# A change to a kernel

A Trainium2 kernel in raw Bass. Each change is traced through the code before it is run; then its result is given, and at the end why.

## The inputs

From the reference program:

~~~python
D_MODEL = 1024
BATCH = 1
SEQ = 512
DEPTH = 2
N_MIXERS = 2
EPS = 1e-6
LRU_WIDTH = 1280
LRU_BLOCKS = 10
LRU_BLOCK_W = LRU_WIDTH // LRU_BLOCKS
LRU_CONV = 4
LRU_C = 8.0
N_HEADS = 16
HEAD_DIM = 64
N_KV = 4
GROUP = N_HEADS // N_KV
N_BRANCH = 3
CMP_BLOCK = 32
CMP_STRIDE = 16
CMP_HIDDEN = 256
SEL_BLOCK = 64
N_SELECT = 8
WINDOW = 512
Q_BLOCK = 64
FORCED_BONUS = 1e4
NEG = -1e30
Q_COLS = N_HEADS * HEAD_DIM
KV_COLS = 2 * N_KV * HEAD_DIM
NSA_IN = Q_COLS + N_BRANCH * KV_COLS + N_BRANCH * N_HEADS
D_FF = 3072
FFN_CONV = 3
GRID_W = 64
Q_BLOCK_2 = 128
N_BRANCHES = 4
BRANCH_WIDTH = 256
A_Q_HEADS = 4
A_KV_HEADS = 2
A_HEAD_DIM = 64
ROPE_THETA = 10000.0
SSM_HEADS = 4
SSM_HEAD_DIM = 64
SSM_GROUPS = 2
SSM_STATE = 128
SSM_CONV = 5
SSM_CHUNK = 128
DIFF_HEADS = 4
DIFF_QK_DIM = 32
DIFF_V_DIM = 64
REL_BUCKETS = 32
REL_MAX_DIST = 128
SGU_GROUPS = 4
SGU_GROUP_DIM = 64
SGU_CHUNK = 128
N_EXPERTS = 16
EC_CAPACITY = 2
D_FF_EXPERT = 1024
PLE_DIM = 256
IN_WIDTH = sum(IN_SIZES)
def setup_inputs(seed=0):
    out = dict(first_inputs(seed))
    for name, value in second_inputs(seed + 1).items():
        if name != "x":
            out[name + "_2"] = value
    return out
def setup_inputs(seed=0):
    import zlib
    import numpy as np
    out = dict(_drawn_inputs(seed))
    spreads = {}
    factors = {'nsa_cmp_b1': 4.101,
     'g_qnorm_2': 8.0,
     'g_knorm_2': 8.0,
     'conv_b_2': 2.722,
     'd_skip_2': 4.017,
     'lambda_q2_2': 3.868,
     'lambda_k2_2': 5.006,
     'g_sgu_2': 2.762,
     'b_spatial_2': 2.82,
     'g_ple_2': 4.461}
    for name, (base, spread) in spreads.items():
        noise = np.random.default_rng([zlib.crc32(name.encode()), seed]).standard_normal(out[name].shape)
        drawn = base * np.exp(spread * noise) if base else spread * noise
        out[name] = __import__('jax').numpy.asarray(drawn.astype(out[name].dtype))
    for name, factor in factors.items():
        out[name] = (out[name] * factor).astype(out[name].dtype)
    return out
~~~

## The kernel

This version passes the check below. Parts that the changes do not touch are left out, as marked.

~~~python
from contextlib import ExitStack, contextmanager
import numpy as np
import concourse.bass as bass
from concourse import mybir
F32 = mybir.dt.float32
U32 = mybir.dt.uint32
F32R = mybir.dt.float32r
ALU = mybir.AluOpType
ACT = mybir.ActivationFunctionType
X = mybir.AxisListType.X
P = 128
TOK = 512
TT = TOK // P
D = 1024
KD = D // P
# ... lines 16 to 24 left out
HEADS, KV, GROUP, HD = 16, 4, 4, 64
CMP, STRIDE, CMP_HID = 32, 16, 256
N_CMP = (TOK - CMP) // STRIDE + 1
SC_W = 32
LAYERS = 2
# ... lines 30 to 34 left out
EXPERTS = 16
CAP = 2 * TOK // EXPERTS
SLOTS = EXPERTS * CAP
PLE = 256
# ... lines 39 to 45 stand in the diff
        ("lru_g", KD), ("lru_cw", LRU_N * LRU_K), ("lru_cb", LRU_N), ("gb0", LRU_N), ("gb1", LRU_N),
# ... lines 47 to 52 left out
    at, out = 0, {}
# ... lines 54 to 61 left out
def const_tables():
    p = np.arange(P)[:, None]
    eye = np.eye(P)
    tables = {
# ... lines 66 to 100 left out
    at, cols, parts = 0, {}, []
# ... lines 102 to 118 left out
    def __init__(self, source, first, slots, width, ring=None):
        self.ring = ring or list(range(first, first + slots))
        self.source, self.slots, self.width = source, len(self.ring), width
        self.units = source.shape[0]
        self.before = []
# ... lines 124 to 143 left out
def build(nc, io):
# ... lines 145 to 147 left out
    whole = ExitStack()
    rounded = {}
    def sbuf(name, shape, dt=F32, parts=False):
        if parts:
            with nc.sbuf_tensor(name + "_r", shape, F32R) as same:
                rounded[name] = same
        return whole.enter_context(nc.sbuf_tensor(name, shape, dt))
    XT = sbuf("XT", [P, KD, TOK])
    HT = sbuf("HT", [P, KD, TOK], parts=True)
    RING = sbuf("RING", [P, 8, SLOT_W], parts=True)
    AR = sbuf("AR", [P, 24 * TOK], parts=True)
# ... lines 159 to 165 stand in the diff
    CST = sbuf("CST", [P, n_const], parts=True)
    PAR = sbuf("PAR", [P, n_par])
    G12 = SM[:, 300:300 + KD]
    R4 = SM[:, 308:308 + TT]
    PS = whole.enter_context(nc.psum_tensor("PS", [P, 8, TOK], F32))
    def par(name, i=0, n=1):
        at, _ = pcol[name]
        return PAR[:, bass.ds(at + i, n)]
    def cst(name, a=0, n=None):
        at, w = ccol[name]
        n = w - a if n is None else n
        return CST[:, at + a:at + a + n]
    def ar(chunk, n=1):
        return AR[:, chunk * TOK:(chunk + n) * TOK]
    def wk(chunk, n=1):
        return WK[:, chunk * TOK:(chunk + n) * TOK]
    def extra(chunk, n=1):
        return EXTRA[:, chunk * TOK:(chunk + n) * TOK]
    def arc(chunk):
        return AR[:, bass.ds(chunk * TOK, TOK)]
    def bank(b, a=0, n=TOK):
# ... lines 187 to 193 stand in the diff
        old = last["sems"]
# ... lines 195 to 197 left out
            def _(pool):
                for x in old:
                    pool.sem_clear(x)
                pool.sem_inc(cleared, 1)
# ... lines 202 to 213 left out
        last.update(block=None, sems=sems, stack=stack)
# ... lines 215 to 217 left out
        def _(pe):
            pe.wait_ge(cleared, n)
        @block.scalar
        def _(act):
            act.wait_ge(cleared, n)
        @block.vector
        def _(dve):
            dve.wait_ge(cleared, n)
        @block.sync
        def _(sp):
            sp.wait_ge(cleared, n)
# ... lines 229 to 239 left out
            yield last["block"], dict(zip(names, sems))
# ... lines 241 to 250 left out
    def prefetch(sp, w, upto=None):
# ... lines 252 to 278 left out
    def defer_act(act, s, gain, highs, prev, first=0, end=KD):
# ... lines 280 to 312 left out
        add = lambda a, b: nc.vector.tensor_tensor(squares[a], squares[a], squares[b], ALU.add).then_inc(s[paired], 1)
# ... lines 314 to 323 left out
    def defer_inverse(dve, s, before, between, mean=None):
# ... lines 325 to 335 left out
        return bass.AP(tensor=rounded[ap.tensor.name], offset=ap.offset, ap=ap.ap)
    def high_part(out, x):
        return nc.scalar.activation(r(out), x, ACT.Copy)
# ... lines 339 to 344 left out
    def split_weights(pool, s, w, high, used, width=None):
# ... lines 346 to 361 left out
    def weight_high(act, s, w, u, j, trip, high, used, width=None):
# ... lines 363 to 367 left out
    def weight_low(dve, s, w, u, j, high, width=None):
# ... lines 369 to 372 left out
    def in_unit(w, j, b, high, xs, k0=0, ready=None):
# ... lines 374 to 380 left out
        for _ in range(n):
            nc.tensor.matmul(bank(b, 0, P), cst("ident"), cst("ident"), start=True, stop=True)
    def first_units(pe, s, high, low, banks, highs, lows, prev, split=None):
# ... lines 384 to 392 left out
        done = []
# ... lines 394 to 485 left out
    lru_in = Weights(io["lru_in"], 0, 6, SLOT_W)
    lru_out = Weights(io["lru_out"], 6, 4, D, [6, 7, 4, 5])
# ... lines 488 to 503 stand in the diff
    t1, t2 = SM[:, 48:48 + LRU_N], SM[:, 64:64 + LRU_N]
    WH = [wk(13, 2), wk(15, 2)]
    XH, XL = [wk(k) for k in range(KD)], [HT[:, k] for k in range(KD)]
    order = [u for p in range(LRU_N // 2) for u in (4 * p, 4 * p + 2, 4 * p + 1, 4 * p + 3)]
# ... lines 508 to 728 left out
                step = Steps(dve, s["dve_step"])
# ... lines 730 to 767 left out
                def conv(n):
                    j = n % 2
                    cw = lambda k: par("lru_cw", n * LRU_K + k)
                    if n >= 2:
                        dve.wait_ge(s["gates"], n - 1)
                    step(v.tensor_scalar(XC[j], XB[j][:, 0:TOK], cw(0), par("lru_cb", n), ALU.mult, ALU.add))
                    for k in range(1, LRU_K):
                        ins = v.scalar_tensor_tensor(out=XC[j], in0=XB[j][:, k:k + TOK], scalar=cw(k), in1=XC[j],
                                                     op0=ALU.mult, op1=ALU.add)
                        if k < LRU_K - 1:
                            step(ins)
                    ins.then_inc(s["conv"], 1)
# ... lines 780 to 849 left out
            def _(sp):
                for j in range(4):
                    prev.slot_free(sp, 4 + j)
                    prefetch(sp, ff_out[l], j + 1)
                stream(sp, w, s["used"])
                for j in range(4):
                    sp.wait_ge(s["used"], 2 * FF_N - 3 + j)
                    prefetch(sp, following, j + 1)
                out.sp(sp)
# ... lines 859 to 916 left out
                step = Steps(dve, s["dve_step"])
# ... lines 918 to 967 left out
        return sum(1 if x.bias is None else 2 for x in items[0:n + 1])
# ... lines 969 to 1066 left out
        at, _ = pcol["cmp_pos"]
        first = at + v * CMP + a * STRIDE
# ... lines 1069 to 1086 left out
            def _(sp):
                for j in range(4):
                    prev.slot_free(sp, 4 + j)
                    prefetch(sp, nsa_v, j + 1)
                sp.dma_start(WG, io["nsa_gate"]).then_inc(s["g_w"], 16)
                sp.dma_start(W2, io["nsa_w2"]).then_inc(s["w2"], 16)
                stream(sp, nsa_in, s["in_proj"])
                for j in range(4):
                    sp.wait_ge(s["in_proj"], 13 + j)
                    prefetch(sp, nsa_w1, j + 1)
                sp.wait_ge(s["w2"], 16)
# ... lines 1098 to 1130 left out
                def high(u):
                    w, j, trip = at(u)
                    weight_high(act, s, w, u, j, trip, WH, s["in_proj"])
# ... lines 1134 to 1155 left out
                def low(u):
                    w, j, _ = at(u)
                    weight_low(dve, s, w, u, j, WH)
# ... lines 1159 to 1201 left out
        def _(sp):
            prefetch(sp, nsa_w1)
            sp.dma_start(HOT, io["hot"]).then_inc(s["hot"], 16)
            stream(sp, nsa_w1, s["used"])
            prefetch(sp, nsa_out)
            sp.wait_ge(s["rows_out"], 2)
            sp.dma_start(rows_dram, BIAS_ROWS).then_inc(s["rows_stored"], 16)
            sp.wait_ge(s["rows_stored"], 16)
        @block.vector
        def _(dve):
            for part in range(16):
                block_part(1, part).then_inc(s["blocks"], 1)
            nc.vector.tensor_tensor(G12, par("mix_g", 0, KD), par("final1_g", 0, KD), ALU.mult).then_inc(s["gain"], 1)
            nc.vector.memset(HID, 0.0).then_inc(s["padded"], 1)
            dve.wait_ge(s["used"], 4)
            nc.vector.memset(VC, 0.0).then_inc(s["padded"], 1)
            dve.wait_ge(s["k_in"], 1)
            for q in range(2):
                nc.vector.tensor_copy(KC[64 * q:64 * q + 64],
                                      bank(q, 0, 2 * SC_W)[64 * q:64 * q + 64].rearrange("p (h c) -> p h c", h=2)
                                      ).then_inc(s["k_out"], 1)
            dve.wait_ge(s["padded"], 2)
            for t in range(TT):
                dve.wait_ge(s["v_in"], t + 1)
                rows = slice(SC_W * t, SC_W * (t + 1))
                nc.vector.tensor_copy(VC[rows, t], bank(2, 0, KV * HD)[rows]).then_inc(s["v_out"], 1)
# ... lines 1228 to 1296 left out
    def sparse_attention():
        with stage("scored maxed exped weighed turned copied summed_v o_copied dve_step spread" + OUT) as (block, s):
# ... lines 1299 to 1308 left out
            def _(sp):
                sp.dma_start(spread_dram, everywhere).then_inc(s["spread"], 16)
                prefetch(sp, ff_in[1])
                out.sp(sp)
                sp.wait_ge(s["spread"], 16)
# ... lines 1314 to 1420 left out
            def _(dve):
                v = nc.vector
                step = Steps(dve, s["dve_step"])
# ... lines 1424 to 1440 left out
                def weigh(n):
                    c, compressed, t, br = place(n)
                    dve.wait_ge(s["exped"], counted(n))
                    if compressed:
                        first = 2 * GROUP * (c // GROUP) + c % GROUP
# ... lines 1446 to 1471 left out
    ple_dram = nc.dram_tensor("ple_products", (P, 6 * TOK), F32, kind="Internal").ap()
# ... lines 1473 to 1476 left out
        return sp.dma_start(SUM_ROWS[h], bass.AP(tensor=sums_dram.tensor, offset=h * TOK, ap=[[0, P], [12 * TOK, 2], [1, TOK]]))
    AQ, AK, CQ, CK, SZ, SX, SBm, SCm, DU = 0, 2, 3, 5, 7, 9, 11, 13, 15
# ... lines 1479 to 1482 left out
    LAM = SM[:, 104:108]
# ... lines 1484 to 1497 left out
    def mix_project(l, prev):
        w = mix_in[l]
        UNITS = len(MIX)
        lam_init = 0.8 - 0.6 * float(np.exp(-0.3 * l))
# ... lines 1502 to 1510 left out
        KI, SQ_KQ = wk(14), [wk(14), wk(15), ar(6)]
        KQ = [AK, AQ, AQ + 1]
        E8, T8, U8, DA = (SM[:, 128 + 32 * n:160 + 32 * n] for n in range(4))
        DL, STEPS, A8 = SM[:, 64:96], SM[:, 0:64], SM[:, 256:264]
        by_head = lambda x: x.rearrange("p (t r) -> p t r", t=TT)
        by_tile = lambda x: x.rearrange("p (t c) -> p t c", t=TT)
# ... lines 1517 to 1525 stand in the diff
                prev.slot_free(sp, 4)
                prev.slot_free(sp, 7)
                if l:
                    at, _ = ccol["cos"]
                    sp.dma_start(PLE_FIRST, io["const"][:, at:at + D]).then_inc(s["tables"], 16)
                sp.dma_start(WDT, io["mix_dt"][l]).then_inc(s["dt_w"], 16)
# ... lines 1532 to 1548 left out
            def _(pe):
                xs = list(zip(XH, XL))
                def project(n):
                    pe.wait_ge(s["w_split"], n + 1)
                    if n >= 4:
                        if n - 4 in by_act:
                            pe.wait_ge(s["kq_free"], n - 4 - unit["k"] + 1)
                        else:
                            pe.wait_ge(s["free"], freed(n - 4))
                    for k in range(KD):
                        at = slice(k * P, (k + 1) * P)
                        mm = three(bank(n % 4), WH[n % 3][:, at], slot(w, n % 4)[:, at], XH[k], XL[k], k == 0, k == KD - 1)
                    mm.then_inc(s["in_proj"], 1)
# ... lines 1562 to 1594 left out
                pe.wait_ge(s["lam_in"], 1)
                pe.wait_ge(s["mean"], 1)
                nc.tensor.matmul(bank(6, 0, 2), cst("ones")[0:DIFF_D], LAM[0:DIFF_D, 0:2], start=True, stop=True).then_inc(s["lam_sum"], 1)
# ... lines 1598 to 1609 stand in the diff
                        mm = nc.tensor.transpose(bank(7, (d * TT + t) * 8, 8), rows[:, t * P:(t + 1) * P], cst("ident")[0:8, 0:8])
                mm.then_inc(s["steps_t"], 1)
# ... lines 1612 to 1623 stand in the diff
                turn_kq(2, 5)
                pe.wait_ge(s["x_scaled"], 2)
                pe.wait_ge(s["kq_squared"], 3)
# ... lines 1627 to 1659 left out
                pe.wait_ge(s["v_out"], 2)
                turn_values(3, 4)
                project(17)
                pe.wait_ge(s["done"], 1)
# ... lines 1664 to 1669 stand in the diff
                    arrived(act, w, u % 4, u // 4)
                    if u >= 3:
                        act.wait_ge(s["in_proj"], u - 2)
                    high_part(WH[u % 3], slot(w, u % 4)).then_inc(s["w_high"], 1)
                def silu(i):
                    act.wait_ge(s["conv"], i + 1)
                    nc.scalar.activation(ar(SX + i), ar(SX + i), ACT.Silu, bias=par("ssm_cb", l * 6 + i)).then_inc(s["silu"], 1)
                def evict_kq(i):
                    n = unit["k"] + i
                    act.wait_ge(s["in_proj"], n + 1)
                    nc.scalar.activation(SQ_KQ[i], bank(n % 4), ACT.Square).then_inc(s["kq_squared"], 1)
                    nc.scalar.activation(ar(KQ[i]), bank(n % 4), ACT.Copy, scale=par("q_g" if i else "k_g", l)).then_inc(s["kq_free"], 1)
# ... lines 1682 to 1690 left out
                    nc.scalar.activation(VM[:, :, col:col + P], by_tile(bank(at)), ACT.Copy).then_inc(s["v_out"], 1)
# ... lines 1692 to 1710 left out
                if not l:
                    nc.scalar.activation(R1, R1, ACT.Sqrt).then_inc(s["root1"], 1)
                nc.scalar.preload_act_table(ACT.Silu)
                high(5)
# ... lines 1715 to 1733 stand in the diff
                nc.scalar.activation(KI, KI, ACT.Sqrt).then_inc(s["k_root"], 1)
# ... lines 1735 to 1738 left out
                act.wait_ge(s["q_mean"], 1)
# ... lines 1740 to 1761 left out
# ... lines 1762 to 1768 stand in the diff
                step = Steps(dve, s["dve_step"])
                def low(u):
                    dve.wait_ge(s["w_high"], u + 1)
                    low_part(slot(w, u % 4), slot(w, u % 4), WH[u % 3]).then_inc(s["w_split"], 1)
# ... lines 1773 to 1780 left out
                def conv(i):
                    cw = lambda k: par("ssm_cw", (l * 6 + i) * SSM_K + k)
                    x, out, mid = CT[i % 2], ar(SX + i), SSM_K // 2
                    dve.wait_ge(s["free"], i + 1)
                    step(v.tensor_scalar(out, x, cw(mid), None, ALU.mult))
                    for k in (0, 1, 3, 4):
                        by = k - mid
                        to, of = (slice(-by, TOK), slice(0, TOK + by)) if by < 0 else (slice(0, TOK - by), slice(by, TOK))
                        ins = v.scalar_tensor_tensor(out=out[:, to], in0=x[:, of], scalar=cw(k), in1=out[:, to],
                                                     op0=ALU.mult, op1=ALU.add)
                        if k < SSM_K - 1:
                            step(ins)
                    ins.then_inc(s["conv"], 1)
# ... lines 1794 to 1797 left out
                    v.tensor_tensor(ROT, bank(at), cst("sin"), ALU.mult).then_inc(s["sin"], 1)
# ... lines 1799 to 1802 left out
                v.tensor_tensor(LAM[0:DIFF_D, 0:2], lam[:, :, 0], lam[:, :, 1], ALU.mult).then_inc(s["lam_in"], 1)
# ... lines 1804 to 1816 left out
                def x_normed(k):
# ... lines 1818 to 1851 left out
                dve.wait_ge(s["conv"], 2)
# ... lines 1853 to 1855 left out
                bias = par("dt_bt", 8 * l, 8).unsqueeze(1).to_broadcast([P, TT, 8])
                step(v.tensor_tensor(by_head(DL), by_head(bank(5, 0, 32)), bias, ALU.add))
# ... lines 1858 to 1898 stand in the diff
                        dt = SCS[:, 2, :, 4 * d + 2 * c:4 * d + 2 * c + 2].unsqueeze(3).to_broadcast([P, TT, 2, 64])
                        v.tensor_tensor(heads(out[:, :, c * P:(c + 1) * P]), heads(by_tile(bank(6 + c))), dt,
                                        ALU.mult).then_inc(s["x_scaled"], 1)
# ... lines 1902 to 1907 left out
                dve.wait_ge(s["q_summed"], 1)
                v.tensor_copy(SM[:, 272:288], bank(6, 0, 16)).then_inc(s["q_mean"], 1)
                evict("u0", ar(DU))
                low(14)
# ... lines 1912 to 1918 stand in the diff
                dve.wait_ge(s["g_squares"], TT)
                v.tensor_scalar(SM[:, 112:116], SM[:, 112:116], 1.0 / BW, EPS, ALU.mult, ALU.add).then_inc(s["g_mean"], 1)
                dve.wait_ge(s["g_root"], 1)
                v.reciprocal(SM[:, 116:120], SM[:, 112:116]).then_inc(s["g_inverse"], 1)
                dve.wait_ge(s["g_inverse"], 1)
# ... lines 1924 to 1938 left out
                    v.tensor_tensor(wk(BR + 6 + c), ar(DU + c), bank(5 + c), ALU.mult).then_inc(s["done"], 1)
# ... lines 1940 to 1988 left out
    def mixers(l):
# ... lines 1990 to 2037 left out
            def _(sp):
                for h in (2, 3):
                    load_sums(sp, h).then_inc(s[f"rows{h}"], 16)
                sp.dma_start(BIAS, skewed).then_inc(s["bias"], 16)
                prefetch(sp, branch[l])
                for h in (2, 3):
                    sp.wait_ge(s[f"rows{h}"], 16)
                sp.wait_ge(s["bias"], 16)
            @block.tensor
            def _(pe):
                products(s, 0)
                products(s, 1)
                for n in range(CUT):
                    scan_pe(pe, s, n)
            @block.scalar
            def _(act):
                for n in range(CUT):
                    scan_act(act, s, n)
            @block.vector
            def _(dve):
                for n in range(CUT):
                    scan_dve(dve, s, n)
                    if n in (3, 5):
                        dve.wait_ge(s[f"rows{2 + n // 4}"], 16)
                        mask(2 + n // 4, s["masked"])
        scanned = s
        ROOTS, RH = SM[:, 308:312 + 4 * TT], SM[:, 312:312 + 4 * TT].rearrange("p (t c h) -> p t c h", t=TT, c=2)
        lam_init = 0.8 - 0.6 * float(np.exp(-0.3 * l))
# ... lines 2066 to 2073 left out
        with stage("gated squared summed mean spread inverse root normed o_out dve_step merge_step gates_in gates free o_scaled"
# ... lines 2075 to 2079 left out
            def _(sp):
# ... lines 2081 to 2086 stand in the diff
                    prefetch(sp, mix_out[l], 3 + j)
                prefetch(sp, mix_out[l])
                load_router(l)(sp)
                for used, slots in AHEAD_SLOTS:
                    if used:
                        sp.wait_ge(s["o_used"], used)
# ... lines 2093 to 2234 left out
                step = Steps(dve, s["dve_step"])
# ... lines 2236 to 2313 left out
                    dve.wait_ge(s["o_scaled"], KD)
# ... lines 2315 to 2350 stand in the diff
    HN_HIGH = OWN[:, :].rearrange("p (t c) -> p t c", t=TT)
    SV = SM[:, 0:16].rearrange("p (a c) -> p a c", a=2)
    PLACES = SM[:, 344:344 + TT * EXPERTS].rearrange("p (t e) -> p t e", t=TT)
    AFID = SM[:, 256:256 + TT * (EXPERTS + 1)].rearrange("p (t e) -> p t e", t=TT)
    router_in = whole.enter_context(nc.semaphore("router_in"))
    ple_filled = whole.enter_context(nc.semaphore("ple_first_filled"))
# ... lines 2357 to 2363 stand in the diff
    PLE_LAST, PT_LAST = ar(22), ar(20, 2)
# ... lines 2365 to 2371 stand in the diff
        out = HOTS[parity].rearrange("p t (e c) -> p t e c", e=2)
        places = PLACES[:, :, bass.ds(i * 2, 2)].unsqueeze(3).to_broadcast([P, TT, 2, CAP])
# ... lines 2374 to 2384 left out
    def route(l, prev):
# ... lines 2386 to 2390 left out
        KEPT = [wk(2), wk(3), wk(16), wk(17)]
# ... lines 2392 to 2398 left out
        with stage("gpsimd_done ple_in ple_out squared sums_in lt_out folded mean root shifted act_exp aff_ready aff_t "
                   "tok_t tok_out picked marks_in marked dve_step") as (block, s):
# ... lines 2401 to 2417 stand in the diff
                router = WR[:, :].rearrange("p (k e) -> p k e", k=KD)
                weight = par("moe_g", l * KD, KD).unsqueeze(2).to_broadcast([P, KD, QUAD])
                nc.gpsimd.tensor_tensor(router, router, weight, ALU.mult).then_inc(s["gpsimd_done"], 1)
                for k in range(KD):
                    prev.x_ready(pool, k)
                    nc.gpsimd.tensor_scalar(HT[:, k], XT[:, k], par("moe_g", l * KD + k), None, ALU.mult).then_inc(s["gpsimd_done"], 1)
                nc.gpsimd.tensor_scalar(TRI, cst("after"), 0.0, None, ALU.is_ge).then_inc(s["gpsimd_done"], 1)
# ... lines 2425 to 2487 left out
            def _(act):
# ... lines 2489 to 2496 left out
                nc.scalar.activation(R4, R4, ACT.Sqrt).then_inc(s["root"], 1)
# ... lines 2498 to 2506 stand in the diff
                    act.wait_ge(s["tok_t"], n + 1)
                    nc.scalar.activation(HN[:, n // 2, (n % 2) * TOK:(n % 2 + 1) * TOK], bank(2 + n % 4), ACT.Copy,
# ... lines 2509 to 2516 left out
                step = Steps(dve, s["dve_step"])
# ... lines 2518 to 2544 left out
    def experts(l):
        PAIRS = EXPERTS // 2
# ... lines 2547 to 2563 left out
            return (6, 7, 2, 3, 4, 5, 6, 7)[k]
# ... lines 2565 to 2578 stand in the diff
                def second_tokens(k):
# ... lines 2580 to 2643 left out
                def pair(i):
                    first, final = i == 0, i == PAIRS - 1
# ... lines 2646 to 2703 left out
            def _(act):
                def taken(group):
                    act.wait_ge(s["x_in"], 2 + group)
                    k = group % 2 * 4
                    both = PS[:, 0:2].rearrange("p b (k e c) -> p (b k) e c", k=2, e=2)
                    for e in range(2):
                        nc.scalar.activation(XE[e][:, k:k + 4], both[:, :, e], ACT.Copy).then_inc(s["x_out"], 1)
                def pair(i):
# ... lines 2712 to 2714 left out
                    nc.scalar.activation(SG, PS[:, 0:2], ACT.Silu).then_inc(s["silu"], 1)
                    if gathers:
                        taken(i - 1)
                    for half in range(2):
                        act.wait_ge(s["turned"], 2 * i + half + 1)
                        nc.scalar.activation(HI[:, 4 * half:4 * half + 4].rearrange("p k c -> p (k c)"), bank(6 + half),
# ... lines 2721 to 2740 stand in the diff
                for i in range(PAIRS):
                    pair(i)
            @block.vector
            def _(dve):
# ... lines 2745 to 2754 left out
                def pair(i):
                    first, final = i == 0, i == PAIRS - 1
                    if not first:
                        y_low(i - 1)
                    if first:
# ... lines 2760 to 2766 stand in the diff
                    if not first:
                        add_back(i - 1)
                    dve.wait_ge(s["silu"], i + 1)
                    dve.wait_ge(s["used"], i * UN + 2 * KD)
# ... lines 2771 to 2798 left out
    def embed(l, prev):
# ... lines 2800 to 2808 left out
        with stage("products_in gates_in scaled_in gates free added last_squared last_paired n_high n_low n_x_high "
# ... lines 2810 to 2852 left out
            def _(sp):
                sp.wait_ge(prev.s["used"], ALL - 7)
                sp.wait_ge(ple_filled, PLE_SIGNALS * (l + 1))
                sp.dma_start(extra(0, 4), ple_dram[:, 0:4 * TOK]).then_inc(s["products_in"], 16)
                if l + 1 < LAYERS:
                    prefetch(sp, mix_in[l + 1])
                sp.wait_ge(prev.s["used"], ALL - 2)
                sp.dma_start(ar(18, 2), ple_dram[:, 4 * TOK:PLE_EARLY * TOK]).then_inc(s["products_in"], 16)
                sp.dma_start(PT_LAST, io["pT"][l]).then_inc(s["products_in"], 16)
                sp.dma_start(PLE_LAST.rearrange("p (c m) -> p c m", c=2),
                             io["ple_p"][l].rearrange("p (c m) -> p c m", c=2)[:, :, PLE_EARLY * P:D]).then_inc(s["products_in"], 16)
                stream(sp, w, s["gates_in"])
                if end:
                    for n, (t, half) in enumerate(PARTS):
                        sp.wait_ge(s["dve_out" if n % 2 else "act_out"], n // 2 + 1)
                        sp.dma_start(io["out"][t * P:(t + 1) * P, half * TOK:(half + 1) * TOK], HT[:, n]).then_inc(s["stored"], 16)
# ... lines 2869 to 3015 left out
def lay_out(a):
# ... lines 3017 to 3031 left out
        at, w = cols[name]
# ... lines 3033 to 3089 left out
    moe = np.empty((LAYERS, EXPERTS // 2, 3, KD, P, 2, D), np.float32)
    for at, name in enumerate(("w_exp_gate_2", "w_exp_up_2")):
# ... lines 3092 to 3098 stand in the diff
    put("ssm_cw", a["conv_w_2"].reshape(LAYERS, SSM_K, 6, P).transpose(3, 0, 2, 1).reshape(P, -1))
# ... lines 3100 to 3123 left out
def kernel(**inputs):
# ... lines 3125 to 3128 left out
    io = {name: nc.dram_tensor(name, a.shape, mybir.dt.from_np(a.dtype), kind="ExternalInput").ap()
          for name, a in arrays.items()}
    io["out"] = nc.dram_tensor("out", (TOK, D), F32, kind="ExternalOutput").ap()
# ... lines 3132 to 3134 left out
~~~

## The check

Each version is built for the chip and then run in the instruction-level simulator with its race detector on. The run must end, and the outputs must be finite and agree with the reference within bounds. A version can fail by a data race, a semaphore race, a deadlock, NaN or inf, wrong values, a read of memory that it has not written, or a refusal by the build. The simulator fills memory that was never written with NaN and refuses most reads of bytes that still belong to an earlier tile.

## Change 1, to the kernel above

~~~diff
--- before.py
+++ after.py
@@ -39,7 +39,9 @@
 QUAD = 32
 SLOT_W = 10 * P
 MOE_W = 2 * D
-MOE_R = 16
+MOE_R = 19
+FIRST_ONCE, TURNING = 2, 16
+DOUBLES = (0, 2, 6, 8, 10, 12, 14)
 SPAN = TOK + 3 * P
 def param_columns():
     widths = [
@@ -159,7 +161,7 @@
     WK = sbuf("WK", [P, 20 * TOK], parts=True)
     EARLY = 3
     EXTRA = sbuf("EXTRA", [P, EARLY * MOE_W], parts=True)
-    OWN = sbuf("OWN", [P, TT * D], parts=True)
+    OWN = sbuf("OWN", [P, 2 * MOE_W], parts=True)
     R1 = sbuf("R1", [P, TOK])[:, :]
     SM = sbuf("SM", [P, 464])
     WR = sbuf("WR", [P, KD * QUAD])
@@ -187,7 +189,7 @@
         return PS[:, b, a:a + n]
     filled = [whole.enter_context(nc.semaphore(f"slot{k}_filled")) for k in range(8)]
     fills = [0] * 8
-    moe_filled = [whole.enter_context(nc.semaphore(f"expert_slot{k}_filled")) for k in range(MOE_R)]
+    moe_filled = {k: whole.enter_context(nc.semaphore(f"expert_slot{k}_filled")) for k in range(MOE_R) if k - 1 not in DOUBLES}
     cleared = whole.enter_context(nc.semaphore("cleared"))
     last = {"sems": None, "stack": None, "n": 0, "block": None, "clears": 0}
     def clear_old(block):
@@ -488,16 +490,21 @@
     ff_in = [Weights(io["ff_in"][l], 0, 4, D) for l in range(2)]
     ff_out = [Weights(io["ff_out"][l], 4, 4, D) for l in range(2)]
     def log1p_exp_neg(step, out, e, tmp, tmp2):
-        v = nc.vector
-        step(v.tensor_scalar(tmp, e, 2.0, None, ALU.add))
-        step(v.reciprocal(tmp, tmp))
+        step(nc.vector.tensor_scalar(tmp, e, 2.0, None, ALU.add))
+        step(nc.vector.reciprocal(tmp, tmp))
+        log1p_series(step, out, e, tmp, tmp2, nc.vector)
+    def log1p_series(step, out, e, tmp, tmp2, v):
         step(v.tensor_tensor(tmp, tmp, e, ALU.mult))
         step(v.tensor_tensor(tmp2, tmp, tmp, ALU.mult))
         step(v.tensor_scalar(out, tmp2, 1.0 / 15, 1.0 / 13, ALU.mult, ALU.add))
         for c in (11, 9, 7, 5, 3, 1):
             step(v.tensor_tensor(out, out, tmp2, ALU.mult))
             step(v.tensor_scalar(out, out, 1.0 / c, None, ALU.add))
-        step(v.scalar_tensor_tensor(out=out, in0=out, scalar=2.0, in1=tmp, op0=ALU.mult, op1=ALU.mult))
+        if v is nc.gpsimd:
+            step(v.tensor_scalar(out, out, 2.0, None, ALU.mult))
+            step(v.tensor_tensor(out, out, tmp, ALU.mult))
+        else:
+            step(v.scalar_tensor_tensor(out=out, in0=out, scalar=2.0, in1=tmp, op0=ALU.mult, op1=ALU.mult))
     XB = [WK[:, 10 * TOK + j * 516:10 * TOK + j * 516 + TOK + LRU_K - 1] for j in range(2)]
     XC, RG, IG, SS, AA, YB = ([ar(10 + 2 * q + j) for j in range(2)] for q in range(6))
     decay, ndecay, e_neg = SM[:, 0:LRU_N], SM[:, 16:16 + LRU_N], SM[:, 32:32 + LRU_N]
@@ -1517,9 +1524,9 @@
         by_act = {unit["k"], unit["q0"], unit["q1"]}
         freed = lambda n: sum(m not in by_act for m in range(n + 1))
         sems = ("in_proj free kq_free dt_w dt_high dt_low dt_in dt_rows dt_turned da_ready da_turned e_ready a_ready e_out sums steps_t "
-                "steps_out conv silu x_t x_scaled kq_squared k_summed k_mean k_root kq_turned sin k_ready q_summed q_mean q_root rq "
-                "v_turned v_out ws bs u_gelu g_squares g_mean g_root g_inverse g_normed mixed done gate_z lam_in lam_sum lam_exp "
-                "lam_ready dve_step tables x_normed masked squared1 paired1 summed1 root1 sums_kept sums_spread")
+                "steps_out conv silu x_t x_scaled kq_squared k_summed k_mean k_root kq_turned sin kq_scaled q_summed q_mean q_root "
+                "v_turned v_out ws bs u_gelu g_squares g_mean g_root g_inverse g_normed mixed done lam_in lam_sum lam_exp "
+                "lam_ready dve_step pool_step dt_shared tables x_normed masked squared1 paired1 summed1 root1 sums_kept sums_spread")
         with stage(sems + DEFER) as (block, s):
             @block.sync
             def _(sp):
@@ -1598,12 +1605,14 @@
                 project(4)
                 project(5)
                 project(6)
+                project(7)
+                project(8)
                 pe.wait_ge(s["da_ready"], 1)
                 pe.wait_ge(s["lam_exp"], 1)
                 for t in range(TT):
                     mm = nc.tensor.transpose(bank(6, t * P, P)[0:8], DA[:, t * 8:(t + 1) * 8], cst("ident"))
                 mm.then_inc(s["da_turned"], 1)
-                project(7)
+                project(9)
                 pe.wait_ge(s["sums"], 2)
                 for d, rows in enumerate((FS, BS)):
                     for t in range(TT):
@@ -1612,12 +1621,10 @@
                 pe.wait_ge(s["kq_squared"], 1)
                 nc.tensor.matmul(bank(4), cst("mean64"), SQ_KQ[0], start=True, stop=True).then_inc(s["k_summed"], 1)
                 turn_kq(0, 5)
-                project(8)
                 turn_x(0)
+                project(10)
                 pe.wait_ge(s["steps_out"], 1)
                 turn_x(1)
-                project(9)
-                project(10)
                 pe.wait_ge(s["k_mean"], 1)
                 turn_kq(1, 4)
                 pe.wait_ge(s["sin"], 1)
@@ -1664,6 +1671,16 @@
                 turn_values(4, 5)
                 for n in range(18, UNITS):
                     project(n)
+            @block.gpsimd
+            def _(pool):
+                step = Steps(pool, s["pool_step"])
+                pool.wait_ge(s["dt_shared"], 1)
+                log1p_series(step, DA, E8, T8, U8, nc.gpsimd)
+                step(nc.gpsimd.tensor_tensor(DL, DL, DA, ALU.add))
+                pool.wait_ge(s["a_ready"], 1)
+                rate = A8.unsqueeze(1).to_broadcast([P, TT, 8])
+                step(nc.gpsimd.tensor_tensor(by_head(DA), by_head(DL), rate, ALU.mult))
+                nc.gpsimd.tensor_scalar(DA, DA, -1.0, None, ALU.mult).then_inc(s["da_ready"], 1)
             @block.scalar
             def _(act):
                 def high(u):
@@ -1715,19 +1732,19 @@
                 silu(0)
                 high(6)
                 silu(1)
+                high(7)
                 silu(2)
                 nc.scalar.activation(A8, par("a_logt", 8 * l, 8), ACT.Exp).then_inc(s["a_ready"], 1)
                 act.wait_ge(s["e_ready"], 1)
                 nc.scalar.activation(E8, E8, ACT.Exp).then_inc(s["e_out"], 1)
                 act.wait_ge(s["lam_sum"], 1)
                 nc.scalar.activation(LAM[:, 0:2], bank(6, 0, 2), ACT.Exp).then_inc(s["lam_exp"], 1)
-                high(7)
                 high(8)
+                evict_kq(0)
                 silu(3)
-                evict_kq(0)
                 high(9)
+                evict_kq(1)
                 silu(4)
-                evict_kq(1)
                 high(10)
                 silu(5)
                 act.wait_ge(s["k_mean"], 1)
@@ -1762,7 +1779,7 @@
                 high(21)
                 for c in range(2):
                     act.wait_ge(s["free"], freed(unit["z0"] + c))
-                    nc.scalar.activation(ar(SZ + c), ar(SZ + c), ACT.Silu).then_inc(s["gate_z"], 1)
+                    nc.scalar.activation(ar(SZ + c), ar(SZ + c), ACT.Silu)
             @block.vector
             def _(dve):
                 v = nc.vector
@@ -1858,41 +1875,38 @@
                 step(v.tensor_scalar(T8, DL, -1.0, None, ALU.mult))
                 v.tensor_tensor(E8, DL, T8, ALU.min).then_inc(s["e_ready"], 1)
                 step(v.tensor_scalar(DL, DL, 0.0, None, ALU.max))
+                low(7)
                 dve.wait_ge(s["e_out"], 1)
-                log1p_exp_neg(step, DA, E8, T8, U8)
-                step(v.tensor_tensor(DL, DL, DA, ALU.add))
-                dve.wait_ge(s["a_ready"], 1)
-                rate = A8.unsqueeze(1).to_broadcast([P, TT, 8])
-                step(v.tensor_tensor(by_head(DA), by_head(DL), rate, ALU.mult))
-                v.tensor_scalar(DA, DA, -1.0, None, ALU.mult).then_inc(s["da_ready"], 1)
-                dve.wait_ge(s["lam_exp"], 1)
-                step(v.tensor_tensor(LAM[:, 2:3], LAM[:, 0:1], LAM[:, 1:2], ALU.subtract))
-                v.tensor_scalar(LAM[:, 3:4], LAM[:, 2:3], -1.0, -lam_init, ALU.mult, ALU.add).then_inc(s["lam_ready"], 1)
-                low(7)
+                step(v.tensor_scalar(T8, E8, 2.0, None, ALU.add))
+                v.reciprocal(T8, T8).then_inc(s["dt_shared"], 1)
+                low(8)
                 dve.wait_ge(s["conv"], 3)
                 evict("c0", CT[0])
                 conv(3)
-                low(8)
+                low(9)
                 dve.wait_ge(s["conv"], 4)
                 evict("c1", CT[1])
+                conv(4)
                 dve.wait_ge(s["da_turned"], 1)
                 ones = cst("ones")[0:8, 0:1].to_broadcast([8, TOK])
                 v.tensor_tensor_scan(FS, ones, bank(6)[0:8], 0.0, ALU.mult, ALU.add).then_inc(s["sums"], 1)
                 v.tensor_tensor_scan(BS[:, ::-1], ones, bank(6)[0:8][:, ::-1], 0.0, ALU.mult, ALU.add).then_inc(s["sums"], 1)
-                conv(4)
-                low(9)
+                dve.wait_ge(s["lam_exp"], 1)
+                step(v.tensor_tensor(LAM[:, 2:3], LAM[:, 0:1], LAM[:, 1:2], ALU.subtract))
+                v.tensor_scalar(LAM[:, 3:4], LAM[:, 2:3], -1.0, -lam_init, ALU.mult, ALU.add).then_inc(s["lam_ready"], 1)
+                low(10)
                 conv(5)
                 dve.wait_ge(s["steps_t"], 1)
                 v.tensor_scalar(STEPS, bank(7, 0, 64), -1.0, None, ALU.mult).then_inc(s["steps_out"], 1)
                 dve.wait_ge(s["k_summed"], 1)
                 v.scalar_tensor_tensor(out=KI, in0=VAR, scalar=EPS, in1=bank(4), op0=ALU.mult, op1=ALU.add).then_inc(s["k_mean"], 1)
-                low(10)
                 rotate(0, 5)
                 dve.wait_ge(s["k_root"], 1)
                 step(v.reciprocal(KI, KI))
-                v.tensor_tensor(ar(AK), ar(AK), KI, ALU.mult).then_inc(s["k_ready"], 1)
+                v.tensor_tensor(ar(AK), ar(AK), KI, ALU.mult).then_inc(s["kq_scaled"], 1)
                 low(11)
                 heads = lambda x: x.rearrange("p t (h c) -> p t h c", h=2)
+                dve.wait_ge(s["da_ready"], 1)
                 for c in range(2):
                     dve.wait_ge(s["x_t"], c + 1)
                     for d, out in enumerate((XF, XB)):
@@ -1912,7 +1926,7 @@
                 x_normed(0)
                 dve.wait_ge(s["q_root"], 1)
                 step(v.reciprocal(SM[:, 272:288], SM[:, 272:288]))
-                v.tensor_scalar(SM[:, 272:288], SM[:, 272:288], HD ** -0.5, None, ALU.mult).then_inc(s["rq"], 1)
+                v.tensor_scalar(SM[:, 272:288], SM[:, 272:288], HD ** -0.5, None, ALU.mult).then_inc(s["kq_scaled"], 1)
                 evict("u1", ar(DU + 1))
                 low(15)
                 x_normed(1)
@@ -2081,6 +2095,7 @@
                 sp.wait_ge(s["masked"], 4)
                 sp.wait_ge(s["scan_exped"], exps(len(SCAN) - 1))
                 prefetch(sp, mix_out[l], 2)
+                moe_load(sp, l, 0)
                 stream(sp, w, s["gates_in"])
                 for j in range(4):
                     sp.wait_ge(s["gates_in"], KD * NB - 3 + j)
@@ -2315,36 +2330,59 @@
         return out
     RING_FLAT = RING.rearrange("p a n -> p (a n)")
     RING_AT = (2, 3, 4, 0, 1)
-    FIRST_PIECES = 15
+    OWN_SLOTS, EARLY_SLOTS, FIRST_PIECES = 2, 2 + EARLY, 17
+    def moe_home(u):
+        return u if u < MOE_R else FIRST_ONCE + (u - MOE_R) % TURNING
+    def moe_turn(u):
+        return 0 if u < MOE_R else 1 + (u - MOE_R) // TURNING
+    def moe_turns(j):
+        return 1 + (len(range(j - FIRST_ONCE, ALL - MOE_R, TURNING)) if FIRST_ONCE <= j < FIRST_ONCE + TURNING else 0)
+    def moe_former(u):
+        return u - (TURNING if moe_turn(u) > 1 else MOE_R - FIRST_ONCE)
     def moe_slot(u):
-        j = u % MOE_R
-        if j < EARLY:
+        j = moe_home(u)
+        if j < OWN_SLOTS:
+            return OWN[:, j * MOE_W:(j + 1) * MOE_W]
+        if j < EARLY_SLOTS:
+            j -= OWN_SLOTS
             return EXTRA[:, j * MOE_W:(j + 1) * MOE_W]
-        if j < 8:
-            j = RING_AT[j - EARLY]
+        if j < 10:
+            j = RING_AT[j - EARLY_SLOTS]
             return RING_FLAT[:, j * MOE_W:(j + 1) * MOE_W]
-        if j < 14:
-            return ar(4 * (j - 8), 4)
+        if j < 16:
+            return ar(4 * (j - 10), 4)
         return wk(4, 4)
-    IN_PIECES = {15: [(cst("dist", 0, 2 * TOK), 0), (R1, 2), (wk(19), 3)]}
+    IN_PIECES = {17: [(cst("dist", 0, 2 * TOK), 0), (R1, 2), (wk(19), 3)],
+                 18: [(wk(2, 2), 0), (HT[:, 6:8].rearrange("p a t -> p (a t)"), 2)]}
     def moe_piece(u, n):
-        if u % MOE_R < FIRST_PIECES:
+        if moe_home(u) < FIRST_PIECES:
             return moe_slot(u)[:, n * TOK:(n + 1) * TOK]
-        to, at = [x for x in IN_PIECES[u % MOE_R] if x[1] <= n][-1]
+        to, at = [x for x in IN_PIECES[moe_home(u)] if x[1] <= n][-1]
         return to[:, (n - at) * TOK:(n - at + 1) * TOK]
+    def moe_group(u):
+        return u - 1 if moe_home(u) - 1 in DOUBLES else u
+    def moe_source(l, u, n):
+        at = u * P * MOE_W
+        return io["moe"][l, at:at + n * P * MOE_W].rearrange("(p w) -> p w", p=P)
     def moe_load(sp, l, u):
-        if u % MOE_R < FIRST_PIECES:
-            sp.dma_start(moe_slot(u), io["moe"][l, u]).then_inc(moe_filled[u % MOE_R], 16)
+        j = moe_home(u)
+        if j in DOUBLES and u < ALL - 1:
+            first = moe_slot(u)
+            both = bass.AP(tensor=first.tensor, offset=first.offset, ap=[list(first.ap[0]), [1, 2 * MOE_W]])
+            sp.dma_start(both, moe_source(l, u, 2)).then_inc(moe_filled[j], 16)
+        elif j < FIRST_PIECES:
+            sp.dma_start(moe_slot(u), moe_source(l, u, 1)).then_inc(moe_filled[j], 16)
         else:
-            for n in range(len(IN_PIECES[u % MOE_R])):
+            for n in range(len(IN_PIECES[j])):
                 moe_load_piece(sp, l, u, n)
     def moe_load_piece(sp, l, u, n):
-        to, at = IN_PIECES[u % MOE_R][n]
-        sp.dma_start(to, io["moe"][l, u][:, at * TOK:at * TOK + to.shape[1]]).then_inc(moe_filled[u % MOE_R], 16)
+        to, at = IN_PIECES[moe_home(u)][n]
+        sp.dma_start(to, moe_source(l, u, 1)[:, at * TOK:at * TOK + to.shape[1]]).then_inc(moe_filled[moe_home(u)], 16)
     def moe_arrived(pe, l, u):
-        j = u % MOE_R
+        u = moe_group(u)
+        j = moe_home(u)
         each = 16 * (len(IN_PIECES[j]) if j >= FIRST_PIECES else 1)
-        pe.wait_ge(moe_filled[j], each * (l * len(range(j, ALL, MOE_R)) + u // MOE_R + 1))
+        pe.wait_ge(moe_filled[j], each * (l * moe_turns(j) + moe_turn(u) + 1))
     HOTS = [wk(b).rearrange("p (t c) -> p t c", t=TT) for b in range(2)]
     HOTS_OF_TWO = [wk(2 * b, 2).rearrange("p (t c) -> p t c", t=TT) for b in range(2)]
     HN = wk(8, 8).rearrange("p (t c) -> p t c", t=TT)
@@ -2357,7 +2395,7 @@
     PLE_FIRST = cst("cos", 0, D)
     UN = 3 * KD
     ALL = EXPERTS // 2 * UN
-    AHEAD_SLOTS = [(0, (10, 11)), (4, (8, 6)), (6, (7, 3)), (7, (4,))]
+    AHEAD_SLOTS = [(0, (12,)), (6, (8, 5))]
     PLE_P, PT_ = ar(16, 4), ar(20, 2)
     PLE_EARLY = 6
     PLE_SIGNALS = 16 * (PLE_EARLY + 3)
@@ -2365,7 +2403,7 @@
     def load_router(l):
         def load(sp):
             sp.dma_start(WR[:, :], io["router"][l]).then_inc(router_in, 16)
-            for u in range(EARLY):
+            for u in (2, 4):
                 moe_load(sp, l, u)
         return load
     def hot_places(i, parity):
@@ -2401,17 +2439,12 @@
             @block.sync
             def _(sp):
                 sp.wait_ge(prev.s["o_banked"], KD)
-                for u in (5, 9):
+                for u in (6, 10):
                     moe_load(sp, l, u)
                 moe_load_piece(sp, l, FIRST_PIECES, 1)
                 moe_load_piece(sp, l, FIRST_PIECES, 2)
                 sp.wait_ge(s["sums_in"], 1)
                 moe_load(sp, l, FIRST_PIECES - 1)
-                for n in range(PLE_EARLY):
-                    sp.wait_ge(s["ple_out"], n + 1)
-                    if n:
-                        sp.wait_ge(ple_filled, PLE_SIGNALS * l + 32 + 16 * n)
-                    sp.dma_start(ple_dram[:, n * TOK:(n + 1) * TOK], KEPT[n % 4]).then_inc(ple_filled, 16)
             @block.gpsimd
             def _(pool):
                 pool.wait_ge(router_in, 16 * (l + 1))
@@ -2498,9 +2531,11 @@
                 nc.scalar.preload_act_table(ACT.Exp)
                 def keep(n):
                     act.wait_ge(s["ple_in"], n + 1)
-                    if n >= 4:
-                        act.wait_ge(ple_filled, PLE_SIGNALS * l + 32 + 16 * (n - 3))
+                    if n == 4:
+                        act.wait_ge(ple_filled, PLE_SIGNALS * l + 32 + 16 * 4)
                     nc.scalar.activation(KEPT[n % 4], bank(6 + n % 2), ACT.Copy).then_inc(s["ple_out"], 1)
+                    act.wait_ge(s["ple_out"], n + 1)
+                    act.dma_start(ple_dram[:, n * TOK:(n + 1) * TOK], KEPT[n % 4]).then_inc(ple_filled, 16)
                 act.wait_ge(s["shifted"], 1)
                 nc.scalar.activation(AF, AF, ACT.Exp).then_inc(s["act_exp"], 1)
                 for n in range(8):
@@ -2565,14 +2600,15 @@
         with stage("used first_in first_out x_in x_out silu hidden turned h_out y_high y_low combs back added hots sel_in sel_out n_high n_low tok_high tok_low") as (block, s):
             @block.sync
             def _(sp):
-                for u in (12, 13):
-                    moe_load(sp, l, u)
+                moe_load(sp, l, 14)
                 sp.wait_ge(ple_filled, PLE_SIGNALS * l + 32 + 16 * PLE_EARLY)
+                moe_load(sp, l, MOE_R - 1)
                 sp.dma_start(PLE_FIRST, io["ple"][l, 0]).then_inc(ple_filled, 16)
                 for u in range(MOE_R, ALL):
-                    sp.wait_ge(s["used"], u - MOE_R + 1)
-                    moe_load(sp, l, u)
-                sp.wait_ge(s["used"], ALL - MOE_R + 6)
+                    if moe_group(u) == u:
+                        sp.wait_ge(s["used"], moe_former(u) + (2 if moe_home(u) in DOUBLES else 1))
+                        moe_load(sp, l, u)
+                sp.wait_ge(s["used"], ALL - 5)
                 prefetch(sp, ple_w[l])
             @block.tensor
             def _(pe):
@@ -2721,20 +2757,22 @@
                                              ACT.Copy).then_inc(s["h_out"], 1)
                     if not i:
                         act.wait_ge(s["x_in"], 1)
+                        act.wait_ge(s["used"], MOE_R)
                         nc.scalar.activation(XE_FLAT[1], PS[:, 0:2].rearrange("p b n -> p (b n)"), ACT.Copy).then_inc(s["x_out"], 1)
-                        for n in range(2 * TT):
-                            at = slice(n % 2 * TOK, (n % 2 + 1) * TOK)
-                            high_part(HN_HIGH[:, n // 2, at], HN[:, n // 2, at]).then_inc(s["tok_high"], 1)
                     if gathers:
                         taken(i)
                     if final:
-                        act.wait_ge(s["used"], ALL - MOE_R + EARLY)
+                        act.wait_ge(s["used"], ALL - 10)
                         act.wait_ge(ple_filled, PLE_SIGNALS * (l + 1))
                         high_part(PLE_HIGH[0][:, 0:D], PLE_FIRST).then_inc(s["n_high"], 1)
                     act.wait_ge(s["sel_out"], i * 3 + 3)
                     for half in range(2):
                         act.wait_ge(s["used"], i * UN + (2 * KD + 4 + 4 * half))
                         nc.scalar.activation(r(YH[:, half]), bank(4 + half), ACT.Copy, scale=VALUE).then_inc(s["y_high"], 1)
+                    if not i:
+                        for n in range(2 * TT):
+                            at = slice(n % 2 * TOK, (n % 2 + 1) * TOK)
+                            high_part(HN_HIGH[:, n // 2, at], HN[:, n // 2, at]).then_inc(s["tok_high"], 1)
                 for k in range(KD):
                     act.wait_ge(s["first_in"], k + 1)
                     nc.scalar.activation(XE[0][:, k], bank(4 + k % 4, k // 4 * P, P), ACT.Copy).then_inc(s["first_out"], 1)
@@ -2760,7 +2798,7 @@
                         hot_places(1, 1).then_inc(s["hots"], 1)
                     elif i % 2 and not final:
                         if i == 1:
-                            dve.wait_ge(ple_filled, PLE_SIGNALS * l + 32 + 16 * PLE_EARLY)
+                            dve.wait_ge(s["used"], MOE_R)
                         else:
                             dve.wait_ge(s["sel_in"], i - 1)
                         hot_places_of_two((i + 1) // 2).then_inc(s["hots"], 1)
@@ -3092,7 +3130,14 @@
         moe[:, :, at] = a[name].reshape(LAYERS, EXPERTS // 2, 2, KD, P, D).transpose(0, 1, 3, 4, 2, 5)
     down = np.stack([a["w_exp_down_2"][:, e::2].reshape(LAYERS, EXPERTS // 2, KD // 2, 2, P, 2, TOK) for e in range(2)], 6)
     moe[:, :, 2] = down.transpose(0, 1, 5, 2, 4, 3, 6, 7).reshape(LAYERS, EXPERTS // 2, KD, P, 2, D)
-    out["moe"] = moe.reshape(LAYERS, EXPERTS // 2 * 3 * KD, P, MOE_W)
+    units = moe.reshape(LAYERS, EXPERTS // 2 * 3 * KD, P, MOE_W)
+    parts, u = [], 0
+    while u < units.shape[1]:
+        home = u if u < MOE_R else FIRST_ONCE + (u - MOE_R) % TURNING
+        n = 2 if home in DOUBLES and u + 1 < units.shape[1] else 1
+        parts.append(units[:, u:u + n].transpose(0, 2, 1, 3).reshape(LAYERS, -1))
+        u += n
+    out["moe"] = np.concatenate(parts, 1)
     put("mix_g", chan(a["g_mix_2"]))
     put("q_g", np.tile(a["g_qnorm_2"].T, (2, 1)))
     put("k_g", np.tile(a["g_knorm_2"].T, (2, 1)))
~~~

### Trace

1. The diff, hunk by hunk.
 - `MOE_R` 16→19, with `FIRST_ONCE`, `TURNING`, `DOUBLES`. `OWN` is written as `2 * MOE_W` = 4096 columns, equal to the old `TT*D`.
 - `moe_filled` becomes a dict.
 - `log1p_series` is split off, with a `gpsimd` form.
 - `mix_project`: semaphore names, PE `project` order, a new pool block, ACT and DVE reordered.
 - Merge stage SP: `moe_load(sp, l, 0)`.
 - Slot maps, paired loads, `moe_arrived`, `AHEAD_SLOTS`, `load_router`.
 - `route`: SP loads; the stores of `KEPT` move to ACT.
 - `experts`: SP stream, ACT waits and the place of `HN_HIGH`, one DVE wait.
 - Host packing of `moe`.

2. Slot map. Homes 0,1 are `OWN`; 2–4 `EXTRA`; 5–9 ring units 2,3,4,0,1; 10–15 `ar(0..23)`; 16 `wk(4,4)`; 17 and 18 are pieces. For u=19, home = 2; u=34 → 17; u=35 → 2; u=191 → 2 + 172%16 = 14. Each pair is adjacent: homes 6,7 are ring units 3,4; 8,9 are 0,1; 14,15 are `ar(16..23)`. The dict leaves out 1,3,7,9,11,13,15, and `moe_group` maps those to their leaders. No missing key among the printed uses.

3. Counts. `ALL` = 192. `moe_turns(2)` = 1+11 = 12 and `moe_turns(14)` = 1 + len(range(12,173,16)) = 12. The turn of 191 is 1+172//16 = 11, so the wait is 16*(12l+12), the number of loads made. At 191, `u < ALL - 1` fails and one unit is loaded; the host's `u + 1 < units.shape[1]` also gives one. Closed.

4. Reuse by the stream. u=19 waits for `used` ≥ 2+2 = 4, u=21 for 5, u=23 for 8, u=34 for 18, u=35 for 19+2 = 21. Each covers both former tenants. Closed by `moe_former(u) + (2 if ...)`.

5. Early loads. Is home 8 (ring 0,1) taken too early? Old units 6 (ring 0) waited for `o_used` 4, and 7 and 3 (rings 1, 2) for 6; new homes 8 and 5 wait for 6. Home 12 is `ar(8..15)`, the old 10 and 11, at 0. Homes 6 (rings 3,4) and 10 (`ar(0..7)`) wait for `o_banked` KD, no earlier than the old waits of 7 and 4. Closed.

6. `OWN` holds units 0,1 until `used` 2, and `HN_HIGH` is the same memory. ACT now passes `act.wait_ge(s["used"], MOE_R)` before writing it: 19 ≥ 2. Closed for that overwrite. The `tok_high` increments now follow the wait on `sel_out` 3. Could DVE wait for `tok_high` before `sel_out`? Those DVE lines are left out, so this is not decided.

7. Home 18 is `wk(2,2)` and `HT[:, 6:8]`. `KEPT` uses wk(2) and wk(3); the load follows `ple_filled` ≥ 32+96, so the stores have landed. The DVE write of the hots at i=1 waits for `used` 19, past unit 18. Closed.

8. `keep(n)` on ACT: the wait on `ple_out` n+1 precedes the DMA, so the copy has completed. At n=4 the count 32+64 is everything issued so far, so no partial increments can fill it; n=5 reuses `KEPT[1]`, covered by it. The Trainium skill's DMA page warns about shared semaphores; the full total makes this safe. Closed.

9. `mix_project`. Pool reads E8 and T8 after `dt_shared`, which DVE raises after its wait on `e_out`; DL was last written by a stepped DVE op before that. DVE reads of `SCS` and DL products come after the new wait on `da_ready`. The pool operands are SM, in SBUF, so no PSUM reaches GpSimd. The `gpsimd` branch avoids `scalar_tensor_tensor`.
 PE cycle? `project(8)` needs `w_split` 9 (DVE `low(8)`, ACT `high(8)` with `in_proj` ≥ 6) and the eviction of unit 4. `project(9)` needs `low(9)`, after `conv(3)`; ACT's `silu(3)` before `high(9)` waits for `conv` 4, raised by that `conv(3)`. `da_turned` is raised before `project(9)`, from pool's `da_ready`, whose `a_ready` comes from ACT earlier. No cycle in the printed order.

10. The tail of `experts`. Last tenants: u=176→15, 177→16, 178→17, 179–181→`EXTRA`, 182–186→ring, 187,188→`ar(0..7)`, 189,190→`ar(8..15)`, 191→14 = `ar(16,4)`. `prefetch(sp, ple_w[l])` waits for 187, past the ring. ACT's wait of 182 clears `EXTRA`. Both agree.

11. The next reader of these slots is `embed`, which the diff leaves alone. Its SP block:
 `sp.wait_ge(prev.s["used"], ALL - 7)`, then `extra(0, 4)`: home 2, last u=179, free at 180. Good.
 `sp.wait_ge(prev.s["used"], ALL - 2)`, then `sp.dma_start(ar(18, 2), ple_dram[...])`.
 Under the old map u % 16, `ar(16,4)` was home 12, last u=188, and `ar(20,4)` was home 13, last u=189; `used` ≥ 190 is exactly both finished. Under the new map `ar(18,2)` is the second half of home 14, whose last tenant is u=191. `used` ≥ 190 means units 0..189 are finished; 190 and 191 are not.

12. Does anything else order it? Unit 191 loads all 2048 columns, since `moe_slot` of home 14 is four chunks and `moe_source(l, u, 1)` is `MOE_W` wide. PE reads it as the last down unit and then raises `used` to 192. SP's own order gives only issue order: the load of 191 is issued after `used` ≥ 177 and SP then waits for 187 and 190. Neither wait shows that the load has landed, and the skill's DMA page states that two DMAs are not ordered by queue. `ple_filled` counts the embedding loads and stores, finished earlier. The next two DMAs (`ar(20,2)`, `ar(22)`) hit home 15, last u=176, and are safe.

13. Could a barrier between `experts` and `embed` hide it? `embed(l, prev)` waits on `prev.s["used"]`, semaphores of the still running stage, at thresholds fitted to the old map. That is the overlapped form; after a barrier these waits would have no purpose. The body of `stage` is left out, so this rests on the printed waits.

14. Forecast. The fault met is the DMA write of `ar(18,2)` against PE's read of unit 191, and against that unit's own load, with nothing between. It is present in layer 0 already and does not depend on timing for a race detector. The unseen `tok_high` order in step 6 is only possible. The expectation is a data race.

Verdict before the run: it fails with a data race (chance of passing: 12 in 100).

### Result

The version failed with a data race.

~~~text
RaceCondition: Single-core race (core 0)
WRITE(AR) without proper synchronization with prior op WRITE(AR) that updates expert_slot14_filled to 192, but this WRITE only waited on expert_slot14_filled >= 176. Both are SDMA packets (numbered per (queue, engine) ring, over the whole run, in the order their producers registered them): prior is packets on HWDGE queue of SP (qSPDynamicHW) engines 0,1,2,3,4,5,6,7,8,9,10,11,12,13,14,15 (#441 on engine 0); current is packets on HWDGE queue of SP (qSPDynamicHW) engines 0,1,2,3,4,5,6,7,8,9,10,11,12,13,14,15 (#451 on engine 0): same ring (engine 0), but no packet from #441 up to (not including) # [cut]
Prior Instruction I-12136 :  SP DMACopy wait:S[st11_used]>=177 out=[dt.float32@AR_set+8192:[[12288, 128], [1, 2048]]] in=[dt.float32@moe_set+50069504:[[2048, 128], [1, 2048]]] queue=qSPDynamicHW mode=Copy oob_is_err=True cce_op=AluOpType.bypass single_packet=False ant_dge_precooked=True  update:S[expert_slot14_filled]+=16
Current Instruction I-14189 :  SP DMACopy wait:S[st11_used]>=190 out=[dt.float32@AR_set+9216:[[12288, 128], [1, 1024]]] in=[dt.float32@ple_products_set+2048:[[3072, 128], [1, 1024]]] queue=qSPDynamicHW mode=Copy oob_is_err=True cce_op=AluOpType.bypass single_packet=False ant_dge_precooked=True  update:S[st12_products_in]+=16
~~~

## Trying a fix

Steps 11 and 12 found it. I-12136 is the load of unit 191 into `ar(16, 4)`, raising `expert_slot14_filled` to 192; I-14189 writes `ar(18, 2)` after `st11_used` 190. A repair has to wait for unit 191's last reader, which raises `used` to `ALL`.

~~~diff
--- before.py
+++ after.py
@@ -2895,5 +2895,5 @@
                 if l + 1 < LAYERS:
                     prefetch(sp, mix_in[l + 1])
-                sp.wait_ge(prev.s["used"], ALL - 2)
+                sp.wait_ge(prev.s["used"], ALL)
                 sp.dma_start(ar(18, 2), ple_dram[:, 4 * TOK:PLE_EARLY * TOK]).then_inc(s["products_in"], 16)
                 sp.dma_start(PT_LAST, io["pT"][l]).then_inc(s["products_in"], 16)
~~~

At 192 PE has finished unit 191, for which it waited on `expert_slot14_filled` 192, so both the landed load and the read precede the new write. PE needs nothing from this DMA to finish `experts`, so no cycle shows. The ring prefetch follows the wait for 187, past unit 186. The remaining risk is a left-out line of `embed` that reuses `ar(0)` to `ar(17)` at an old threshold, or a fault first met in layer 1. Chance of passing: 76 in 100.

The patched version passed the check.

The pass confirms that the wait for `ALL` orders the write of `ar(18, 2)` after unit 191; it was not run on a chip. It cures the fault and keeps the change. It gives up the overlap of that load with the last two units, and holds back `PT_LAST` and `PLE_LAST`, whose chunks were free after unit 176. That PE needs nothing from this DMA was a guess at left-out lines.

## Why change 1 failed

The rule is the DMA page's in the Trainium skill: a shared queue or ring does not order two DMAs' writes; a wait on the first one's completion semaphore does, made by the issuing engine or, as here after the patch, by PE before the signal for which SP waits. Before the change, chunks 16 to 19 last held unit 188, since 188%16 = 12, so embed's wait for `ALL - 2` came after their last use. A chip could take wrong weights for unit 191, or a late load over the products; not run.

The trace in hindsight. Steps 10 to 12 decided it: the last tenants were recounted under the new map and set against embed's unchanged threshold. Step 12 named both the load-against-load pair, which the message reports, and PE's read, which it does not. Step 6 left the `tok_high` order open and step 13 inferred the overlap of stages from printed waits; step 5 took `o_banked` KD as later than `o_used` 7 without printed proof. The message confirms the overlap of step 13: an st12 load waits on `st11_used`. The patched version changes only the one wait, so in the simulator the open order of step 6 held. The trace named no second fault, and the run showed none.

To carry over. When a ring's length or slot map changes, recompute the last tenant of every slot and compare it with each later stage's fixed threshold on the old counter, even in code that the diff leaves alone.
